# A change to a kernel

A Trainium2 kernel in Tile. Each change is traced through the code before it is run; then its result is given, and at the end why.

## The inputs

From the reference program:

~~~python
D_MODEL = 1024
BATCH = 1
SEQ = 512
DEPTH = 1
DEC_BATCH = 1
DEC_SEQ = 2048
PAST_LEN = 128
HEAD_DIM = 64
DIFF_HEADS = D_MODEL // (4 * HEAD_DIM)
DIFF_VDIM = 2 * HEAD_DIM
DIFF_WIDTH = DIFF_HEADS * DIFF_VDIM
SWA_HEADS = D_MODEL // (2 * HEAD_DIM)
SWA_KV_HEADS = SWA_HEADS // 4
SWA_GROUP = SWA_HEADS // SWA_KV_HEADS
SWA_WIDTH = SWA_HEADS * HEAD_DIM
MIX_WIDTH = DIFF_WIDTH + SWA_WIDTH
WINDOW = 128
BLOCK = 128
QBLOCK = 128
N_EXPERTS = 16
EXPERT_FF = 1024
CAPACITY_FACTOR = 2
ROPE_THETA = 10000.0
EPS = 1e-6
W_DQ = DIFF_HEADS * 2 * HEAD_DIM
W_DK = DIFF_HEADS * 2 * HEAD_DIM
W_DV = DIFF_WIDTH
W_SQ = SWA_HEADS * HEAD_DIM
W_SK = SWA_KV_HEADS * HEAD_DIM
W_SV = SWA_KV_HEADS * HEAD_DIM
IN_WIDTH = W_DQ + W_DK + W_DV + W_SQ + W_SK + W_SV
kernel_name = "hymba_diff_band_gqa_expert_choice_encoder"
_drawn_inputs = setup_inputs
def setup_inputs(seed: int = 0) -> dict:
    key = jax.random.key(seed)
    ks = jax.random.split(key, 24)
    f32 = jnp.float32
    nrm = lambda k, shape, s: jax.random.normal(k, shape, f32) * s
    gain = lambda k, shape: 1.0 + 0.05 * jax.random.normal(k, shape, f32)
    return {
        "x_prompt": nrm(ks[0], (BATCH, SEQ, D_MODEL), 1.0),
        "x_sample": nrm(ks[1], (DEC_BATCH, DEC_SEQ, D_MODEL), 1.0),
        "attn_norm": gain(ks[2], (DEPTH, D_MODEL)),
        "w_in": nrm(ks[3], (DEPTH, D_MODEL, IN_WIDTH), D_MODEL ** -0.5),
        "diff_q_norm": gain(ks[4], (DEPTH, HEAD_DIM)),
        "diff_k_norm": gain(ks[5], (DEPTH, HEAD_DIM)),
        "lambda_q1": nrm(ks[6], (DEPTH, HEAD_DIM), 0.1),
        "lambda_k1": nrm(ks[7], (DEPTH, HEAD_DIM), 0.1),
        "lambda_q2": nrm(ks[8], (DEPTH, HEAD_DIM), 0.1),
        "lambda_k2": nrm(ks[9], (DEPTH, HEAD_DIM), 0.1),
        "diff_subln": gain(ks[10], (DEPTH, DIFF_VDIM)),
        "swa_q_norm": gain(ks[11], (DEPTH, HEAD_DIM)),
        "swa_k_norm": gain(ks[12], (DEPTH, HEAD_DIM)),
        "swa_sink": nrm(ks[13], (DEPTH, SWA_HEADS), 0.5),
        "w_out": nrm(ks[14], (DEPTH, MIX_WIDTH, D_MODEL), MIX_WIDTH ** -0.5),
        "ffn_norm": gain(ks[15], (DEPTH, D_MODEL)),
        "w_router": nrm(ks[16], (DEPTH, D_MODEL, N_EXPERTS), D_MODEL ** -0.5),
        "w_gate": nrm(ks[17], (DEPTH, N_EXPERTS, D_MODEL, EXPERT_FF), D_MODEL ** -0.5),
        "w_up": nrm(ks[18], (DEPTH, N_EXPERTS, D_MODEL, EXPERT_FF), D_MODEL ** -0.5),
        "w_down": nrm(ks[19], (DEPTH, N_EXPERTS, EXPERT_FF, D_MODEL), EXPERT_FF ** -0.5),
    }
def setup_inputs(seed=0):
    import zlib
    import numpy as np
    out = dict(_drawn_inputs(seed))
    spreads = {}
    factors = {'lambda_q1': 87.24,
     'lambda_k2': 100.924,
     'swa_q_norm': 6.672,
     'swa_k_norm': 8.0,
     'swa_sink': 8.0,
     'lambda_k1': 3.313}
    for name, (base, spread) in spreads.items():
        noise = np.random.default_rng([zlib.crc32(name.encode()), seed]).standard_normal(out[name].shape)
        drawn = base * np.exp(spread * noise) if base else spread * noise
        out[name] = __import__('jax').numpy.asarray(drawn.astype(out[name].dtype))
    for name, factor in factors.items():
        out[name] = (out[name] * factor).astype(out[name].dtype)
    return out
~~~

## The kernel

This version passes the check below. Parts that the changes do not touch are left out, as marked.

~~~python
import math
from contextlib import ExitStack
import concourse.bass as bass
import concourse.tile as tile
from concourse import mybir
from concourse.masks import make_identity
F32 = mybir.dt.float32
F32R = mybir.dt.float32r
BF = mybir.dt.bfloat16
I32 = mybir.dt.int32
AF = mybir.ActivationFunctionType
OP = mybir.AluOpType
AX = mybir.AxisListType.X
PSUM = bass.MemoryType.PSUM
DRAM = bass.MemoryType.DRAM
P = 128
D = 1024
KD = D // P
HD = 64
NS, NP = 16, 4
NB = NS + NP
T = NB * P
HEADS = 4
E = 16
CS, CP = 256, 64
NTOK = CS + CP
FF = 1024
SCALE = 1.0 / math.sqrt(HD)
# ... lines 29 to 34 stand in the diff
    def pool(stack, name, bufs=1, space=None, side=None):
        if space is DRAM:
            return stack.enter_context(tc.tile_pool(name=name, bufs=bufs, space=space))
        kw = {} if space is None else {"space": space}
        if side is not None:
            kw["side"] = side
        return stack.enter_context(tc.tile_pool(name=name, bufs=bufs, reuse_waits="tile", **kw))
    with ctx:
        cst = pool(ctx, "cst")
        keep = pool(ctx, "keep")
        dram = pool(ctx, "dram", space=DRAM)
        ctx.enter_context(tc.manual_schedule())
        q_d = dram.tile([HEADS, 2, P, T], F32, name="q_d")
        k_d = dram.tile([HEADS, 2, P, T], F32, name="k_d")
        v_d = dram.tile([T, 512], F32, name="v_d")
        do_d = dram.tile([T, 512], F32, name="do_d")
        so_d = dram.tile([512, T], F32, name="so_d")
        n2s_d = dram.tile([NS * P, D], F32, name="n2s_d")
        n2p_d = dram.tile([NP * P, D], F32, name="n2p_d")
        rstd_all = keep.tile([P, NB], F32, name="rstd_all")
        epsx_all = keep.tile([P, NB], F32, name="epsx_all")
        attn_g = cst.tile([P, KD], F32, name="attn_g")
        ident = cst.tile([P, P], F32, name="ident")
# ... lines 58 to 60 left out
        subln8 = cst.tile([P, 2 * HD], F32, name="subln8")
        nsink = cst.tile([P, 8], F32, name="nsink")
        neglam = cst.tile([P, 1], F32, name="neglam")
        iota_s = cst.tile([P, CS], BF, name="iota_s")
        iota_p = cst.tile([P, 2 * CP], BF, name="iota_p")
        pid_i = cst.tile([P, NS], I32, name="pid_i")
        bid_i = cst.tile([P, NS], I32, name="bid_i")
# ... lines 68 to 70 left out
        def pow_mhalf(out, in_, n):
            nc.gpsimd.tensor_tensor(out, in_, nhalf[:, :n], op=OP.pow)
        def split_w(hi, lo, raw, gain=None):
            if gain is None:
                nc.scalar.activation(hi, raw, AF.Copy)
                nc.vector.tensor_sub(lo, raw, hi.bitcast(F32))
            else:
                nc.scalar.activation(hi, raw, AF.Copy, scale=gain)
                nc.vector.scalar_tensor_tensor(lo, raw, gain, hi.bitcast(F32), op0=OP.mult, op1=OP.subtract)
# ... lines 80 to 83 left out
        def posblk(b):
            return b if b < NS else b - NS
        with ExitStack() as st:
            wp1 = pool(st, "wA1")
            wpv = pool(st, "wAv")
            wp0 = pool(st, "wA0")
            xrp = pool(st, "xrA", 2)
            xsp = pool(st, "xsA", 2)
            one = pool(st, "oneA", 1)
            wk = pool(st, "wkA", 2)
# ... lines 94 to 96 left out
            ps = pool(st, "psA", 2, PSUM)
            ps1 = pool(st, "psA1", 1, PSUM)
# ... lines 99 to 102 left out
            def x_tiles(p=None):
                return [(p or xsp).tile([P, KD, P], F32R, name=f"x{c}", bufs=1 if p else 2) for c in "hl"]
            def split_x(xr, eng=nc.vector, p=None):
                xh, xl = x_tiles(p)
                nc.scalar.activation(xh, xr, AF.Copy)
# ... lines 108 to 113 left out
            def stats(b, xt):
                s = wk.tile([P, 2], F32, name="xstat")
                nc.scalar.activation(xt, xt, AF.Square, accum_out=s[:, 0:1])
# ... lines 117 to 141 left out
            def squares(z, n):
                sq = wk.tile([P, 512], F32, name="sq")
                nc.scalar.activation(sq[:, :n], z, AF.Square)
                return sq
            def rope_1(z, G, tab, b, sq_first=True):
                n = G * HD
                if sq_first:
                    sq = squares(z, n)
                gc, gs = tab
                pb = posblk(b)
                t1 = (wk.tile([P, 512], F32, name="t1") if G == 8 else smp.tile([P, P], F32, name="t1k", bufs=2))
                t2 = wk.tile([P, 512], F32, name="t2")
# ... lines 154 to 161 left out
                if not sq_first:
                    sq = squares(z, n)
                return t1, sq, G, b
            def rope_2(r):
                t1, sq, G, b = r
                n = G * HD
                ss = wk.tile([P, 8], F32, name="ss")
# ... lines 169 to 175 left out
            def rope_b(r, eng=nc.vector):
                t1, f, G = r
                v = t1[:, :G * HD].rearrange("p (g d) -> p g d", d=HD)
                eng.tensor_tensor(v, v, f[:, :G, None].to_broadcast([P, G, HD]), op=OP.mult)
            def split_pairs(pk, q, n):
                for h in range(n):
                    nc.tensor.transpose(pk[:, h, :], q[:, h * P:(h + 1) * P], ident)
                hl = wk.tile([P, HEADS, 2, P], F32R, name="hl")
# ... lines 184 to 186 left out
            def store_pairs(dst, q, b):
                pk = ps1.tile([P, HEADS, P], F32, name="pk", tag="pk")
                hl = split_pairs(pk, q, HEADS)
# ... lines 190 to 195 left out
            def proj(z, xhl, w, n=512, at=None):
                for k in range(KD):
                    mm_k(z, xhl, w, k, n)
                    if at is not None:
                        at(k)
# ... lines 201 to 219 left out
            Z, R, X = {}, {}, {}
# ... lines 221 to 276 left out
            wv = new_w(wpv, "wv")
            RING = 4
            SQ, SV, SM, RK, RQ, M8 = {}, {}, {}, {}, {}, {}
            for b in range(3, NB):
                end = b == NB - 1
# ... lines 282 to 299 left out
                if end:
                    wq = new_w(wp0, "w0")
# ... lines 302 to 318 left out
            wkv = [[t[:, s, k] for k in range(KD)] for s in range(2)]
# ... lines 320 to 322 left out
            def values(b, z):
                v = wk.tile([P, 512], F32, name="vv", tag="vv")
                nc.scalar.activation(v, z, AF.Copy, scale=rstd_all[:, b:b + 1])
                nc.sync.dma_start(v_d[b * P:(b + 1) * P, :], v)
# ... lines 327 to 361 left out
            def store_k(b):
                t1, f, G = RK[b]
                kd = smp.tile([P, 2, 2, HD], F32, name="kd", bufs=2)
# ... lines 365 to 367 left out
            def store_k2(b):
                pk = ps1.tile([P, HEADS, P], F32, name="pk", tag="pk")
                for g in range(2):
                    nc.tensor.transpose(pk[:, g, :], RK[b][:, g].rearrange("p r d -> p (r d)"), ident)
                sl = b % RING
                tok = slice(sl * P, (sl + 1) * P)
                nc.scalar.activation(skT[:, :, 0, tok], pk[:, :2], AF.Copy)
                nc.vector.tensor_sub(skT[:, :, 1, tok], pk[:, :2], skT[:, :, 0, tok].bitcast(F32))
                if sl < 2:
                    nc.sync.dma_start(skT[:, :, :, (sl + RING) * P:(sl + RING + 1) * P].bitcast(F32),
                                      skT[:, :, :, tok].bitcast(F32))
            def store_q(b):
                pk = ps1.tile([P, HEADS, P], F32, name="pk", tag="pk")
                for p in range(HEADS):
                    nc.tensor.transpose(pk[:, p, :], RQ[b][0][:, p * P:(p + 1) * P], ident)
                qs = sq2 if b % 2 else smp.tile([P, HEADS, 2, P], F32R, name="sqs", bufs=1)
                half = [slice(r * HD, (r + 1) * HD) for r in range(2)]
                for r in range(2):
                    nc.scalar.activation(qs[half[r], :, r], pk[half[r]], AF.Copy)
                for r in range(2):
                    nc.vector.tensor_sub(qs[half[1 - r], :, r], pk[half[r]], qs[half[r], :, r].bitcast(F32))
                SQ[b] = qs.rearrange("p h r t -> p (h r) t")
            def window(b):
                first, last = (0, NS - 1) if b < NS else (NS, NB - 1)
                lo_b, hi_b = max(b - 1, first), min(b + 1, last)
                return lo_b, hi_b - lo_b + 1
            def band_s(b, h):
                lo_b, nk = window(b)
                m0 = P if lo_b == b else 0
                keys = slice(lo_b % RING * P, (lo_b % RING + nk) * P)
# ... lines 398 to 402 left out
                nc.tensor.matmul(s[:, :w], SQ[b][:, h, :], skT[:, g, 0, keys], start=True, stop=False)
                nc.tensor.matmul(s[:, :w], SQ[b][:, h, :], skT[:, g, 1, keys], start=False, stop=True)
                sm = SM[b, h] = smp.tile([P, 3 * P], F32, name="sm", bufs=7)
                nc.vector.tensor_tensor_reduce(sm[:, :w], s[:, :w], mask3[:, m0:m0 + w], scale=1.0,
                                               scalar=NEG, op0=OP.add, op1=OP.max, accum_out=M8[b][:, 4, h:h + 1])
            def band_p(b, c):
                m8 = M8[b]
                hs = slice(2 * c, 2 * c + 2)
                nc.vector.scalar_tensor_tensor(m8[:, 0, hs], m8[:, 4, hs], -SCALE, nsink[:, hs], op0=OP.mult, op1=OP.min)
                nc.vector.tensor_sub(m8[:, 1, hs], m8[:, 0, hs], nsink[:, hs])
            def band_e(b, h):
                w = window(b)[1] * P
                m8 = M8[b]
                sm = SM[b, h]
                nc.scalar.activation(sm[:, :w], sm[:, :w], AF.Exp, bias=m8[:, 0, h:h + 1], scale=SCALE,
                                     accum_out=m8[:, 2, h:h + 1])
                if h % 2:
                    nc.scalar.activation(m8[:, 1, h - 1:h + 1], m8[:, 1, h - 1:h + 1], AF.Exp)
            def band_n(b, c):
                w = window(b)[1] * P
                m8 = M8[b]
                hs = slice(2 * c, 2 * c + 2)
                nc.vector.tensor_add(m8[:, 2, hs], m8[:, 2, hs], m8[:, 1, hs])
                nc.vector.reciprocal(m8[:, 3, hs], m8[:, 2, hs])
                for i in range(2 * c, 2 * c + 2):
                    sm = SM[b, i]
                    nc.gpsimd.tensor_scalar(sm[:, :w], sm[:, :w], m8[:, 3, i:i + 1], 1.0, op0=OP.mult, op1=OP.mult)
            PO, PT = {}, {}
            def band_t(b, h):
                nk = window(b)[1]
                c, i = divmod(h, 2)
                if i == 0:
                    PT[b, c] = ptp.tile([P, 2, 3, 2, P], F32R, name="pt")
                pt = PT[b, c]
                p = ps.tile([P, 3, P], F32, name="bt")
                sm = SM.pop((b, h))
                for j in range(nk):
                    nc.tensor.transpose(p[:, j, :], sm[:, j * P:(j + 1) * P], ident)
                nc.scalar.activation(pt[:, 0, :nk, i], p[:, :nk], AF.Copy)
                nc.vector.tensor_sub(pt[:, 1, :nk, i], p[:, :nk], pt[:, 0, :nk, i].bitcast(F32))
            def band_v(b, c):
                lo_b, nk = window(b)
                g = c // 2
                pt = PT.pop((b, c))
                if c % 2 == 0:
                    PO[b, g] = ps1.tile([P, 2, 2, P], F32, name="po", tag="po")
                n = 0
                for j in range(nk):
                    for s in range(2):
                        nc.tensor.matmul(PO[b, g][:, c % 2], SV[lo_b + j][:, g], pt[:, s, j],
# ... lines 453 to 459 stand in the diff
                nc.gpsimd.dma_start(so_d[g * 4 * HD:(g + 1) * 4 * HD, b * P:(b + 1) * P].rearrange("(i d) t -> d i t", d=HD),
                                    o[:HD])
            def kv_post(b, z):
                r1 = rope_1(z[:, :128], 2, tab_k, b, False)
                v = smp.tile([P, 2, 2, HD], F32R, name="sv", bufs=5)
                zv = z[:, 128:256].rearrange("p (g d) -> p g d", g=2)
                nc.scalar.activation(v[:, :, 0], zv, AF.Copy, scale=rstd_all[:, b:b + 1])
                return r1, v, zv
            def kv_post2(b, r1, v, zv):
                nc.vector.scalar_tensor_tensor(v[:, :, 1], zv, rstd_all[:, b:b + 1], v[:, :, 0].bitcast(F32),
                                               op0=OP.mult, op1=OP.subtract)
                SV[b] = v.rearrange("p g s d -> p g (s d)")
                RK[b] = rope_2(r1)
            def rope_q(b, r1):
                RQ[b] = rope_2(r1)
            def next_x(b, i):
                if i == 0:
                    X[b] = x_tiles()
                k = slice(2 * i, 2 * i + 2)
                xh, xl = X[b]
                nc.scalar.activation(xh[:, k], xr[b][:, k], AF.Copy)
                nc.gpsimd.tensor_sub(xl[:, k], xr[b][:, k], xh[:, k].bitcast(F32))
            events = []
            clock = [0]
            def at(dt, f, *args):
                events.append((clock[0] + dt, len(events), f, args))
            def tick(dt):
                clock[0] += dt
                while True:
                    due = [e for e in events if e[2] is not None and e[0] <= clock[0]]
                    if not due:
                        return
# ... lines 492 to 514 stand in the diff
                    t = 5 * h
                    at(t + 1, band_s, b, h)
                    if h % 2:
                        at(t + 1, band_p, b, h // 2)
                        at(t + 3, band_e, b, h - 1)
                        at(t + 7, band_e, b, h)
                        at(t + 11, band_n, b, h // 2)
                    at(t + 30, band_t, b, h)
                    if h % 2:
                        at(t + 38, band_v, b, h // 2)
                    if h % 4 == 3:
                        at(t + 40, band_o, b, h // 4)
            store_pairs(q_d, R[NB - 1, 0][0], NB - 1)
            part_q(0)
            rope_b(R[NB - 1, 1])
            store_pairs(k_d, R[NB - 1, 1][0], NB - 1)
            part_k(0)
            for i in range(4):
                next_x(1, i)
            xr[2] = load_xr(2)
            late_consts()
            for b in range(1, NB):
                if b + 2 < NB:
                    xr[b + 2] = load_xr(b + 2)
                if b + 1 < NB:
                    for i in range(4):
# ... lines 541 to 743 stand in the diff
        slotp = keep.tile([P, NP, E], F32, name="slotp")
        auxs = keep.tile([P, NS, E, 5], BF, name="auxs")
        auxp = keep.tile([P, NP, E, 5], BF, name="auxp")
        wsp = pool(ctx, "wsE", 3)
        tk = pool(ctx, "topk")
        pst = pool(ctx, "psT", 1, PSUM)
        def choose(aff, slot, nb, C, bits, nm):
            wk, ps = tk, pst
            nj = (1 << bits) - 1
            th = wk.tile([P, E], I32, name="th" + nm, bufs=1)
            cand = wk.tile([P, nj, E], I32, name="cand" + nm, bufs=1)
            cmp = wk.tile([P, nj, nb, E], BF, name="cmp" + nm, bufs=1)
            t = wk.tile([P, nj, E], F32, name="t" + nm, bufs=1)
            r = wk.tile([P, E], I32, name="r" + nm, bufs=1)
            nc.vector.memset(th, 0)
            bit = 30
            while bit:
# ... lines 761 to 764 left out
                if nb > nj:
                    for j in range(nj):
                        nc.vector.tensor_tensor(cmp[:, j], aff, cf[:, j, None, :].to_broadcast([P, nb, E]), op=OP.is_ge)
                else:
                    for b in range(nb):
# ... lines 770 to 773 left out
                for b in range(nb):
                    nc.tensor.matmul(cv, ones, cmp[:, :, b, :], start=(b == 0), stop=(b == nb - 1))
                nc.vector.tensor_scalar(t, cv, float(C), float(1 << bit), op0=OP.is_ge, op1=OP.mult)
                with nc.allow_low_precision(reason="sums of at most seven equal powers of two are exact"):
                    nc.vector.tensor_reduce(r, t.rearrange("p j e -> p e j"), axis=AX, op=OP.add)
                nc.vector.tensor_tensor(th, th, r, op=OP.bitwise_or)
            thb = th.bitcast(F32)[:, None, :].to_broadcast([P, nb, E])
            m = wk.tile([P, 2, nb, E], BF, name="gteq" + nm, bufs=1)
# ... lines 782 to 784 left out
            n = 2 * nb * E
            s0 = wk.tile([P, 2, nb, E], F32, name="s0" + nm, bufs=1)
# ... lines 787 to 789 left out
            run = [wk.tile([P, 2, nb, E], F32, name=f"run{i}" + nm, bufs=1) for i in range(2)]
            nc.vector.tensor_copy(run[0], tot_v)
            st, cur = 1, 0
            while st < nb:
                x, y = run[cur], run[1 - cur]
                nc.vector.tensor_tensor(y[:, :, st:], x[:, :, st:], x[:, :, :nb - st], op=OP.add)
                nc.vector.tensor_copy(y[:, :, :st], x[:, :, :st])
                st, cur = 2 * st, 1 - cur
            incl = run[cur]
# ... lines 799 to 804 left out
            nc.vector.tensor_tensor(s0[:, 1], s0[:, 1], incl[:, 0, nb - 1, None, :].to_broadcast([P, nb, E]), op=OP.add)
            for s in range(2):
                nc.vector.scalar_tensor_tensor(s0[:, s], s0[:, s], -4096.0, m[:, s], op0=OP.add, op1=OP.mult)
            nc.vector.scalar_tensor_tensor(slot, s0[:, 0], 4096.0, s0[:, 1], op0=OP.add, op1=OP.add)
            yield
        def gate_parts(aff, aux, nb, nm):
            nc.vector.tensor_copy(aux[:, :, :, 0], pid_i[:, :nb, None].to_broadcast([P, nb, E]))
            nc.vector.tensor_copy(aux[:, :, :, 1], bid_i[:, :nb, None].to_broadcast([P, nb, E]))
            r = tk.tile([P, nb, E], F32, name="gres" + nm, bufs=1)
# ... lines 814 to 819 left out
        for e in range(E):
            chunks += [a["w_gu"][e, f] for f in range(FF // P)]
            chunks += [a["w_dn"][e, half, q] for half in range(2) for q in range(2)]
        state = {"load": 0, "split": 0, "raw": {}, "w": {}}
        def w_load():
            i = state["load"]
# ... lines 826 to 838 left out
        with ExitStack() as st:
# ... lines 840 to 848 left out
            def load_mx(b):
                tok = slice(b * P, (b + 1) * P)
# ... lines 851 to 857 left out
            def split_m(mx):
                hi = wk.tile([P, KD, P], F32R, name="mth")
                lo = wk.tile([P, KD, P], F32R, name="mtl")
                pt = ps.tile([P, KD, P], F32, name="dpt", bufs=2)
# ... lines 862 to 866 left out
            def split_n(src):
                pt = ps.tile([P, KD, P], F32, name="dpt", bufs=2)
# ... lines 869 to 899 left out
            def router(b):
                out, n2d, r, aff = where(b)
                nh, nl = NT_[b]
                pr = ps.tile([P, 512], F32, name="dr")
# ... lines 904 to 909 left out
                sm = wk.tile([P, 4], F32, name="dsm")
# ... lines 911 to 981 left out
        with ExitStack() as st:
# ... lines 983 to 997 left out
            def pick(x):
# ... lines 999 to 1001 left out
                for gi in range(3):
                    nb = NS if gi < 2 else NP
# ... lines 1004 to 1021 left out
            def turn(x, k):
# ... lines 1023 to 1025 left out
                pt = ps.tile([P, 512], F32, name="pt", bufs=1)
# ... lines 1027 to 1086 left out
            X = []
# ... lines 1088 to 1095 left out
            for e in range(E):
# ... lines 1097 to 1099 left out
                x.hl = xp.tile([P, KD, 2 * P], F32R, name="hl", bufs=1)
# ... lines 1101 to 1155 left out
~~~

## The check

Each version is built for the chip and then run in the instruction-level simulator with its race detector on. The run must end, and the outputs must be finite and agree with the reference within bounds. A version can fail by a data race, a semaphore race, a deadlock, NaN or inf, wrong values, a read of memory that it has not written, or a refusal by the build. The simulator fills memory that was never written with NaN and refuses most reads of bytes that still belong to an earlier tile. Tile gives a tile its slot at its first write; tiles of one tag take their slots in the order in which the code first writes them, while other ready work may be reordered; a deadlock over slots is found when the kernel is built.

## Change 1, to the kernel above

~~~diff
--- before.py
+++ after.py
@@ -29,6 +29,62 @@
 EPS = 1e-6
 LAM_INIT = 0.8 - 0.6 * math.exp(-0.3 * 0)
 NEG = -1e30
+class Plan:
+    def __init__(s):
+        s.ops, s.last, s.readers, s.rings = [], {}, {}, {}
+    def op(s, turn, engine, length, f, *args, r=(), w=(), ring=None):
+        i = len(s.ops)
+        deps = {s.last[k] for k in [*r, *w] if k in s.last}
+        for k in w:
+            deps |= s.readers.pop(k, set())
+            s.last[k] = i
+        for name, n, key in [] if ring is None else ring if isinstance(ring, list) else [ring]:
+            keys = s.rings.setdefault(name, [])
+            if keys:
+                deps.add(keys[-1][1][0])
+            if len(keys) >= n:
+                deps |= set(keys[-n][1])
+            keys.append((key, []))
+        for k in r:
+            s.readers.setdefault(k, set()).add(i)
+        for keys in s.rings.values():
+            for key, users in keys:
+                if key in r or key in w:
+                    users.append(i)
+        s.ops.append((engine, length, f, args, deps - {i}, turn))
+        return i
+    def run(s):
+        n = len(s.ops)
+        after = [[] for _ in range(n)]
+        left = [len(o[4]) for o in s.ops]
+        for i, o in enumerate(s.ops):
+            for d in o[4]:
+                after[d].append(i)
+        free, wait, ready = {}, {}, [0.0] * n
+        for i in range(n):
+            if not left[i]:
+                wait.setdefault(s.ops[i][0], []).append(i)
+        order = []
+        for _ in range(n):
+            best = None
+            for e, c in wait.items():
+                if c:
+                    t = max(free.get(e, 0.0), min(ready[i] for i in c))
+                    turn, i = min((s.ops[i][5], i) for i in c if ready[i] <= t)
+                    if best is None or (t, turn, i) < best[:3]:
+                        best = t, turn, i, e
+            t, _, i, e = best
+            wait[e].remove(i)
+            order.append((t, i))
+            end = free[e] = t + s.ops[i][1]
+            for j in after[i]:
+                lat = 0.0 if s.ops[j][0] == e else 0.2 if e == "pe" else 0.1
+                ready[j] = max(ready[j], end + lat)
+                left[j] -= 1
+                if not left[j]:
+                    wait.setdefault(s.ops[j][0], []).append(j)
+        for t, i in sorted(order):
+            s.ops[i][2](*s.ops[i][3])
 def hybrid_encoder_kernel(tc, a, out_s, out_p):
     nc = tc.nc
     ctx = ExitStack()
@@ -453,7 +509,7 @@
                                          start=(n == 0), stop=(n == 2 * nk - 1))
                         n += 1
             def band_o(b, g):
-                o = wk.tile([P, 4, P], F32, name="bo", tag="vv")
+                o = wk.tile([P, 4, P], F32, name="bo", tag="vv" if b < NB - 1 else "t2")
                 po = PO[b, g].rearrange("p c i t -> p (c i) t")
                 nc.scalar.activation(o[:HD], po[HD:], AF.Copy)
                 nc.vector.tensor_add(o[:HD], o[:HD], po[:HD])
@@ -492,23 +548,23 @@
                     e = min(due, key=lambda e: e[:2])
                     events[e[1]] = (e[0], e[1], None, None)
                     e[2](*e[3])
-            def part_k(b):
+            def part_k(b, dt=1):
                 zk = zt()
-                proj(zk[:, :256], X[b], wkv, 256, lambda k: tick(1))
+                proj(zk[:, :256], X[b], wkv, 256, lambda k: tick(dt))
                 kv = kv_post(b, zk)
                 at(3, kv_post2, b, *kv)
                 at(14, store_k, b)
                 at(22, store_k2, b)
-            def part_q(b):
+            def part_q(b, dt=2):
                 z = zt()
-                proj(z, X[b], wq, 512, lambda k: tick(2))
+                proj(z, X[b], wq, 512, lambda k: tick(dt))
                 r1 = rope_1(z, 8, tab_q, b, False)
                 at(10, rope_q, b, r1)
                 at(14, lambda: rope_b(RQ[b], nc.gpsimd))
                 at(34, store_q, b)
-            def part_v(b):
+            def part_v(b, dt=2):
                 z = zt()
-                proj(z, X[b], wv, 512, lambda k: tick(2))
+                proj(z, X[b], wv, 512, lambda k: tick(dt))
                 values(b, z)
             def band(b):
                 for h in range(8):
@@ -541,203 +597,233 @@
                         at(4 + 8 * i, next_x, b + 1, i)
                 if b >= 2:
                     band(b - 2)
-                part_k(b)
-                part_q(b)
-                part_v(b)
+                if b < NB - 2:
+                    part_k(b)
+                    part_q(b)
+                    part_v(b)
+                else:
+                    part_k(b, 2)
+                    part_q(b, 3)
             for b in range(NB - 2, NB):
                 band(b)
-                tick(40)
+                part_v(b, 5)
             tick(100)
         wrw = pool(ctx, "wrE", 2, side="right")
         with ExitStack() as st:
-            pp = pool(st, "pC", 2)
-            wk = pool(st, "wkC", 3)
-            kp = pool(st, "kC", 2)
+            pp = pool(st, "pC", 3)
+            kp1 = pool(st, "kC1")
+            kp0 = pool(st, "kC0")
+            qp = pool(st, "qC", 4)
+            vp = pool(st, "vC", 2)
+            wk = pool(st, "wkC", 6)
             pss = pool(st, "psC", 3, PSUM)
             ps1 = pool(st, "psC1", 1, PSUM)
-            def load_heads(heads, b0, nb):
-                n = nb * P
-                tok = slice(b0 * P, b0 * P + n)
-                t = kp.tile([P, 14336], F32R, name="kqv")
-                per = 7 * n
-                res = []
-                for i, h in enumerate(heads):
-                    u = t[:, i * per:(i + 1) * per]
-                    kd = u[:, :4 * n].rearrange("p (c s n) -> p c s n", c=2, s=2)
-                    qd = u[:, 4 * n:6 * n].rearrange("p (c n) -> p c n", c=2)
-                    vd = u[:, 6 * n:].bitcast(F32).rearrange("p (b d) -> p b d", d=P)
+            keys, values, queries = {}, {}, {}
+            def load_k(t, src):
+                for r in range(2):
                     for c in range(2):
-                        for s in range(2):
-                            nc.sync.dma_start(qd[s * HD:(s + 1) * HD, c, :].bitcast(F32),
-                                              q_d[h, s, c * HD:(c + 1) * HD, tok])
-                            src = k_d[h, s, c * HD:(c + 1) * HD, tok]
-                            nc.sync.dma_start(kd[:64, c, s, :].bitcast(F32), src)
-                            nc.sync.dma_start(kd[64:, c, s, :].bitcast(F32), src)
-                    nc.sync.dma_start(vd, v_d[tok, h * P:(h + 1) * P].rearrange("(b p) d -> p b d", p=P))
-                    res.append((kd, qd, vd))
-                return res
+                        nc.sync.dma_start(t[r * HD:(r + 1) * HD, c].bitcast(F32), src[:, c])
+            def load_keys(h):
+                k = (kp1 if h % 2 else kp0).tile([P, 2, 2, NS * P], F32R, name="kd")
+                load_k(k, k_d[h, :, :, :NS * P].rearrange("s (c d) t -> d c s t", d=HD))
+                keys[h] = k
+            def load_values(h):
+                v = vp.tile([P, NS, P], F32, name="vd")
+                nc.sync.dma_start(v, v_d[:NS * P, h * P:(h + 1) * P].rearrange("(b p) d -> p b d", p=P))
+                values[h] = v
+            def load_queries(h, i):
+                q = queries[h, i] = qp.tile([P, 2, 4 * P], F32R, name="qd")
+                for s in range(2):
+                    nc.sync.dma_start(q[s * HD:(s + 1) * HD].bitcast(F32),
+                                      q_d[h, s, :, 4 * i * P:4 * (i + 1) * P].rearrange("(c d) t -> d c t", d=HD))
+            def load_prompt_keys():
+                k = kp1.tile([P, 2, 2 * HEADS, NP * P], F32R, name="kd")
+                load_k(k, k_d[:, :, :, NS * P:].rearrange("h s (c d) t -> d c (h s) t", d=HD))
+                keys["p"] = k
+            def load_prompt_values():
+                v = vp.tile([P, NP, HEADS * P], F32, name="vd")
+                nc.sync.dma_start(v, v_d[NS * P:, :].rearrange("(b p) d -> p b d", p=P))
+                values["p"] = v
+            VW = 768
             class Unit:
-                def __init__(u, data, h, b0, nb, i):
-                    u.kd, u.qd, u.vd = data
-                    u.h, u.b0, u.nb, u.i = h, b0, nb, i
-                    u.n = nb * P
-                    u.pr = [pp.tile([P, NS * P], F32, name="p0", bufs=3), pp.tile([P, NS * P], F32, name="p1")]
-                    u.S, u.sm, u.nm, u.mx = {}, {}, {}, {}
-                    u.r = wk.tile([P, 2], F32, name="cr")
+                small = False
+                def __init__(u, n, h, i):
+                    u.n, u.h, u.i, u.nb = n, h, i, NP if u.small else NS
+                    u.S = {}
+                def keys(u, c, hl, k0):
+                    return keys[u.h][:, c, hl, k0:k0 + 512]
+                def values(u, kb):
+                    return values[u.h][:, kb, :]
                 def qk(u, s, c, k0):
+                    q = queries[u.h, (NS if u.small else u.i) // 4][:, c, u.i % 4 * P:(u.i % 4 + 1) * P]
                     for hl in range(2):
-                        nc.tensor.matmul(s, u.qd[:, c, u.i * P:(u.i + 1) * P], u.kd[:, c, hl, k0:k0 + 512],
-                                         start=(hl == 0), stop=(hl == 1))
+                        nc.tensor.matmul(s, q, u.keys(c, hl, k0), start=(hl == 0), stop=(hl == 1))
                 def q(u, j):
                     c, half = divmod(j, 2)
-                    s = pss.tile([P, 1024], F32, name="s")
+                    s = u.S[j] = pss.tile([P, 1024], F32, name="s")
                     for jj in range(2):
                         u.qk(s[:, jj * 512:(jj + 1) * 512], c, half * 1024 + jj * 512)
+                def m(u, j):
+                    if j == 0:
+                        u.mx = wk.tile([P, 2, 3], F32, name="cmx")
+                    m = u.mx[:, j // 2]
+                    nc.vector.tensor_reduce(m[:, j % 2:j % 2 + 1], u.S[j], axis=AX, op=OP.max)
+                    if j % 2:
+                        nc.vector.tensor_scalar(m[:, 2:], m[:, 0:1], m[:, 1:2], -SCALE, op0=OP.max, op1=OP.mult)
+                def exp(u, j):
+                    c, half = divmod(j, 2)
+                    if j == 0:
+                        u.pr = {}
+                        u.sm = wk.tile([P, 2, 2], F32, name="csum")
                     if half == 0:
-                        u.mx[c] = wk.tile([P, 2], F32, name="cmx")
-                    nc.vector.tensor_reduce(u.mx[c][:, half:half + 1], s, axis=AX, op=OP.max)
-                    u.S[j] = s
-                    if half:
-                        u.nm[c] = wk.tile([P, 1], F32, name="nm")
-                        nc.vector.tensor_scalar(u.nm[c], u.mx[c][:, 0:1], u.mx[c][:, 1:2], -SCALE, op0=OP.max, op1=OP.mult)
-                def exp(u, c, half):
-                    if half == 0:
-                        u.sm[c] = wk.tile([P, 2], F32, name="csum")
-                    nc.scalar.activation(u.pr[c][:, half * 1024:(half + 1) * 1024], u.S[2 * c + half], AF.Exp,
-                                         bias=u.nm[c], scale=SCALE, accum_out=u.sm[c][:, half:half + 1])
-                def q_small(u):
-                    s = pss.tile([P, 2, 512], F32, name="s")
-                    for c in range(2):
-                        u.qk(s[:, c], c, 0)
-                    mx = wk.tile([P, 2], F32, name="cmx")
-                    nc.vector.tensor_reduce(mx, s, axis=AX, op=OP.max)
-                    nc.vector.tensor_scalar(mx, mx, -SCALE, None, op0=OP.mult)
-                    sm = wk.tile([P, 2], F32, name="csum")
-                    for c in range(2):
-                        nc.scalar.activation(u.pr[c][:, :512], s[:, c], AF.Exp, bias=mx[:, c:c + 1], scale=SCALE,
-                                             accum_out=sm[:, c:c + 1])
-                    u.sm = sm
-                def combine(u):
-                    p0, p1 = u.pr
-                    if u.nb == NS:
-                        for c in range(2):
-                            nc.vector.tensor_add(u.sm[c][:, 0:1], u.sm[c][:, 0:1], u.sm[c][:, 1:2])
-                            nc.vector.reciprocal(u.r[:, c:c + 1], u.sm[c][:, 0:1])
-                        parts = [(slice(0, 1024), True), (slice(1024, 2048), False)]
+                        u.pr[c] = pp.tile([P, NS * P], F32, name=f"p{c}")
+                    nc.scalar.activation(u.pr[c][:, half * 1024:(half + 1) * 1024], u.S.pop(j), AF.Exp,
+                                         bias=u.mx[:, c, 2:], scale=SCALE, accum_out=u.sm[:, c, half:half + 1])
+                def sums(u):
+                    u.r = wk.tile([P, 2], F32, name="cr")
+                    nc.vector.tensor_add(u.r, u.sm[:, :, 0], u.sm[:, :, 1])
+                    u.ratio()
+                def ratio(u):
+                    u.rs = wk.tile([P, 2], F32, name="crs")
+                    nc.vector.reciprocal(u.rs, u.r)
+                    nc.vector.scalar_tensor_tensor(u.r[:, 1:2], u.r[:, 0:1], neglam, u.rs[:, 1:2], op0=OP.mult, op1=OP.mult)
+                def combine_v(u):
+                    p0, p1 = (u.pr[c] if u.small else u.pr[c][:, :VW] for c in range(2))
+                    nc.vector.scalar_tensor_tensor(p0, p1, u.r[:, 1:2], p0, op0=OP.mult, op1=OP.add)
+                def combine_p(u, i):
+                    p0, p1 = (u.pr[c] if u.small else u.pr[c][:, VW:] for c in range(2))
+                    if i == 0:
+                        nc.gpsimd.tensor_scalar(p1, p1, u.r[:, 1:2], 1.0, op0=OP.mult, op1=OP.mult)
                     else:
-                        nc.vector.reciprocal(u.r, u.sm)
-                        parts = [(slice(0, 512), True)]
-                    r0, r1 = u.r[:, 0:1], u.r[:, 1:2]
-                    nc.vector.tensor_mul(r1, r1, neglam)
-                    for sl, dve in parts:
-                        nc.gpsimd.tensor_scalar(p1[:, sl], p1[:, sl], r1, 1.0, op0=OP.mult, op1=OP.mult)
-                        if not dve:
-                            nc.gpsimd.tensor_scalar(p0[:, sl], p0[:, sl], r0, 1.0, op0=OP.mult, op1=OP.mult)
-                            nc.gpsimd.tensor_tensor(p0[:, sl], p0[:, sl], p1[:, sl], op=OP.add)
-                def combine_v(u):
-                    p0, p1 = u.pr
-                    w = 1024 if u.nb == NS else 512
-                    nc.vector.scalar_tensor_tensor(p0[:, :w], p0[:, :w], u.r[:, 0:1], p1[:, :w], op0=OP.mult, op1=OP.add)
+                        nc.gpsimd.tensor_tensor(p0, p0, p1, op=OP.add)
                 def t(u, g):
-                    if g == 0:
-                        u.aT = pp.tile([P, NS, P], F32, name="aT", bufs=3)
-                    pt = ps1.tile([P, 4, P], F32, name="cpt")
+                    u.pt = ps1.tile([P, 4, P], F32, name="cpt")
                     for j in range(4):
                         kb = 4 * g + j
-                        nc.tensor.transpose(pt[:, j, :], u.pr[0][:, kb * P:(kb + 1) * P], ident)
-                    nc.scalar.activation(u.aT[:, 4 * g:4 * g + 4, :], pt, AF.Copy)
+                        nc.tensor.transpose(u.pt[:, j, :], u.pr[0][:, kb * P:(kb + 1) * P], ident)
+                def tc(u, g):
+                    if g == 0:
+                        u.aT = pp.tile([P, NS, P], F32, name="aT", bufs=2)
+                    nc.scalar.activation(u.aT[:, 4 * g:4 * g + 4, :], u.pt, AF.Copy)
                 def pv(u, g):
                     if g == 0:
                         u.po = ps1.tile([P, P], F32, name="cpo")
                     for j in range(4):
                         kb = 4 * g + j
-                        nc.tensor.matmul(u.po, u.aT[:, kb, :], u.vd[:, kb, :], start=(kb == 0), stop=(kb == u.nb - 1))
-                def fin(u):
-                    u.o = wk.tile([P, P], F32, name="co")
-                    nc.vector.tensor_copy(u.o, u.po)
-                def fin2(u):
-                    sq = wk.tile([P, P], F32, name="csq")
-                    ss = u.ss = wk.tile([P, 3], F32, name="css")
-                    nc.scalar.activation(sq, u.o, AF.Square, accum_out=ss[:, 0:1])
-                    nc.vector.tensor_scalar(ss[:, 1:2], ss[:, 0:1], 1.0 / P, EPS, op0=OP.mult, op1=OP.add)
-                    pow_mhalf(ss[:, 2:3], ss[:, 1:2], 1)
-                def fin3(u):
-                    nc.vector.scalar_tensor_tensor(u.o, u.o, u.ss[:, 2:3], subln8, op0=OP.mult, op1=OP.mult)
-                    b = u.b0 + u.i
+                        nc.tensor.matmul(u.po, u.aT[:, kb, :], u.values(kb), start=(kb == 0), stop=(kb == u.nb - 1))
+                def fin(u, i):
+                    if i == 0:
+                        u.o = wk.tile([P, P], F32, name="co")
+                        nc.vector.tensor_scalar(u.o, u.po, u.rs[:, 0:1], None, op0=OP.mult)
+                    elif i == 1:
+                        u.ss = wk.tile([P, 3], F32, name="css")
+                        nc.scalar.activation(wk.tile([P, P], F32, name="csq", bufs=2), u.o, AF.Square,
+                                             accum_out=u.ss[:, 0:1])
+                    elif i == 2:
+                        nc.vector.tensor_scalar(u.ss[:, 1:2], u.ss[:, 0:1], 1.0 / P, EPS, op0=OP.mult, op1=OP.add)
+                    elif i == 3:
+                        pow_mhalf(u.ss[:, 2:3], u.ss[:, 1:2], 1)
+                    else:
+                        nc.vector.scalar_tensor_tensor(u.o, u.o, u.ss[:, 2:3], subln8, op0=OP.mult, op1=OP.mult)
+                def store(u, late):
+                    b = u.i + (NS if u.small else 0)
+                    (nc.gpsimd if late else nc.sync).dma_start(do_d[b * P:(b + 1) * P, u.h * P:(u.h + 1) * P], u.o)
+                def plan(u, pl):
+                    k, q = ("k", u.h), ("q", u.h, u.i // 4)
+                    op = lambda kind, *a, **kw: pl.op(u.n + TURN[kind], *a, **kw)
+                    s, m, p, r = ([(u, x, j) for j in range(4)] for x in "smpr")
+                    for c in range(2):
+                        for j in range(2 * c, 2 * c + 2):
+                            op(f"q{j}", "pe", 0.87, u.q, j, r=[k, q], w=[s[j]], ring=("s", 3, s[j]))
+                            op(f"m{j}", "dve", 1.15 + 0.25 * (j % 2), u.m, j, r=[s[j]] + m[:j], w=[m[j]])
+                        for j in range(2 * c, 2 * c + 2):
+                            op(f"e{j}", "act", 1.1, u.exp, j, r=[s[j], m[2 * c], m[2 * c + 1]] + p[:j], w=[p[j]],
+                               ring=None if j % 2 else (f"p{c}", 3, p[j]))
+                    op("r", "dve", 0.5, u.sums, r=p, w=[r[0]])
+                    op("v", "dve", 0.95, u.combine_v, r=[r[0], p[2], p[3]], w=[p[0]])
+                    op("c", "pool", 1.8, u.combine_p, 0, r=[r[0]], w=[p[2], p[3]])
+                    op("c", "pool", 2.9, u.combine_p, 1, r=[p[2], p[3]], w=[p[1]])
+                    u.plan_out(op, ("v", u.h), p)
+                def plan_out(u, op, v, p):
+                    t, a, o, f = (u, "t"), (u, "a"), (u, "o"), (u, "f")
+                    for g in range(u.nb // 4):
+                        op(f"t{g}", "pe", 0.44, u.t, g, r=p[:1] if g == 0 else p[:2], w=[t], ring=("t", 1, t))
+                        op(f"a{g}", "act", 0.5, u.tc, g, r=[t], w=[(a, g)], ring=None if g else ("a", 2, (a, g)))
+                        op(f"o{g}", "pe", 0.87, u.pv, g, r=[(a, g), (a, 0), v], w=[o], ring=None if g else ("o", 1, o))
+                    for i, (e, d) in enumerate((("dve", 0.27), ("act", 0.3), ("dve", 0.13), ("pool", 0.5), ("dve", 0.27))):
+                        op("f", e, d, u.fin, i, r=[o] if i == 0 else [], w=[f])
                     late = u.h == HEADS - 1 and u.i >= u.nb - 4
-                    (nc.gpsimd if late else nc.sync).dma_start(do_d[b * P:(b + 1) * P, u.h * P:(u.h + 1) * P], u.o)
-            heads_p = load_heads(range(HEADS), NS, NP)
-            seq = [(NS, NP, h, i) for h in range(HEADS) for i in range(NP)]
-            U = {}
-            for n in range(len(seq) + 3):
-                if n == 0:
-                    head_s = load_heads([0], 0, NS)
-                if n < len(seq):
-                    b0, nb, h, i = seq[n]
-                    U[n] = Unit(heads_p[h], h, b0, nb, i)
-                    U[n].q_small()
-                if 0 <= n - 3:
-                    U[n - 3].pv(0)
-                if 0 <= n - 2 < len(seq):
-                    U[n - 2].t(0)
-                if 0 <= n - 1 < len(seq):
-                    U[n - 1].combine_v()
-                if 0 <= n - 3:
-                    U[n - 3].fin()
-                    U[n - 3].fin2()
-                    U[n - 3].fin3()
-                if n < len(seq):
-                    U[n].combine()
-            seq = [(h, i) for h in range(HEADS) for i in range(NS)]
-            U = {}
-            for n in range(len(seq) + 3):
-                u = None
-                if n < len(seq):
-                    h, i = seq[n]
-                    if i == 0:
-                        hd = head_s[0]
-                    if i == 2 and h + 1 < HEADS:
-                        head_s = load_heads([h + 1], 0, NS)
-                    u = U[n] = Unit(hd, h, 0, NS, i)
-                v = U.get(n - 2)
-                w = U.get(n - 1)
-                x = U.get(n - 3)
-                if u:
-                    u.q(0)
-                if w:
-                    w.exp(1, 0)
-                if x:
-                    x.fin2()
-                if v:
-                    v.t(1)
-                    v.pv(0)
-                if w:
-                    w.exp(1, 1)
-                    w.combine()
-                if u:
-                    u.q(1)
-                if x:
-                    x.fin3()
-                if v:
-                    v.t(2)
-                    v.pv(1)
-                if u:
-                    u.exp(0, 0)
-                    u.q(2)
-                if v:
-                    v.t(3)
-                    v.pv(2)
-                if u:
-                    u.exp(0, 1)
-                if w:
-                    w.combine_v()
-                if u:
-                    u.q(3)
-                if v:
-                    v.pv(3)
-                    v.fin()
-                if w:
-                    w.t(0)
+                    op("f", "pool" if late else "sp", 1.1 if late else 0.1, u.store, late, r=[f])
+            class Prompt(Unit):
+                small = True
+                def q(u):
+                    u.S = pss.tile([P, 2, 512], F32, name="s", tag="s")
+                    for c in range(2):
+                        u.qk(u.S[:, c], c, 0)
+                def m(u):
+                    u.mx = wk.tile([P, 2], F32, name="pmx")
+                    nc.vector.tensor_reduce(u.mx, u.S, axis=AX, op=OP.max)
+                    nc.vector.tensor_scalar(u.mx, u.mx, -SCALE, None, op0=OP.mult)
+                def keys(u, c, hl, k0):
+                    return keys["p"][:, c, 2 * u.h + hl]
+                def values(u, kb):
+                    return values["p"][:, kb, u.h * P:(u.h + 1) * P]
+                def exp(u):
+                    u.pr = [pp.tile([P, NS * P], F32, name=f"p{c}")[:, :NP * P] for c in range(2)]
+                    u.r = wk.tile([P, 2], F32, name="cr")
+                    for c in range(2):
+                        nc.scalar.activation(u.pr[c], u.S[:, c], AF.Exp, bias=u.mx[:, c:c + 1], scale=SCALE,
+                                             accum_out=u.r[:, c:c + 1])
+                def plan(u, pl):
+                    s, m, p = (u, "s"), (u, "m"), (u, "p")
+                    op = lambda kind, *a, **kw: pl.op(u.n, *a, **kw)
+                    op("q", "pe", 0.87, u.q, r=["kp", ("q", u.h, NS // 4)], w=[s], ring=("s", 3, s))
+                    op("m", "dve", 1.3, u.m, r=[s], w=[m])
+                    op("e", "act", 1.2, u.exp, r=[s, m], w=[p], ring=[("p0", 3, p), ("p1", 3, p)])
+                    op("r", "dve", 0.35, u.ratio, w=[p])
+                    if u.i % 2:
+                        op("c", "pool", 0.75, u.combine_p, 0, w=[p])
+                        op("c", "pool", 1.2, u.combine_p, 1, w=[p])
+                    else:
+                        op("v", "dve", 0.7, u.combine_v, w=[p])
+                    u.plan_out(op, "vp", [p])
+            TURN = dict(a0=-0.01, a1=-0.49, a2=0.61, a3=0.45, c=-1.42, e0=2.6, e1=2.66, e2=-0.18, e3=-0.49, f=-0.45, m0=0.03, m1=-3.4, m2=3.71, m3=1.29, o0=3.18, o1=1.34, o2=7.13, o3=1.53, q0=0.59, q1=1.65, q2=1.38, q3=-2.66, r=-0.28, t0=2.07, t1=-1.63, t2=1.25, t3=0.21, v=0.48)
+            pl = Plan()
+            def plan_queries(h, i):
+                pl.op(-1, "load", 2, load_queries, h, i, w=[("q", h, i)], ring=("qd", 4, ("q", h, i)))
+            def plan_keys(h):
+                pl.op(-1, "load", 20, load_keys, h, w=[("k", h)], ring=(f"kd{h % 2}", 1, ("k", h)))
+            def plan_values(h):
+                pl.op(-1, "load", 5, load_values, h, w=[("v", h)], ring=("vd", 2, ("v", h)))
+            pl.op(-1, "load", 8, load_prompt_keys, w=["kp"], ring=("kd1", 1, "kp"))
+            plan_queries(0, NS // 4)
+            plan_queries(1, NS // 4)
+            pl.op(-1, "load", 4, load_prompt_values, w=["vp"], ring=("vd", 2, "vp"))
+            plan_queries(2, NS // 4)
+            plan_queries(3, NS // 4)
+            plan_keys(0)
+            stream = [(h, i) for h in range(HEADS) for i in range(NS // 4)]
+            n = 0
+            for h in range(HEADS):
+                for i in range(NP):
+                    Prompt(n, h, i).plan(pl)
+                    n += 1
+                if stream and h:
+                    plan_queries(*stream.pop(0))
+            plan_values(0)
+            plan_keys(1)
+            plan_queries(*stream.pop(0))
+            for h in range(HEADS):
+                for i in range(NS):
+                    Unit(n, h, i).plan(pl)
+                    n += 1
+                    if i % 4 == 3 and stream:
+                        plan_queries(*stream.pop(0))
+                    if i == 3 and h + 1 < HEADS:
+                        if h:
+                            plan_keys(h + 1)
+                        plan_values(h + 1)
+            pl.run()
         affs = keep.tile([P, NS, E], F32, name="affs")
         affp = keep.tile([P, NP, E], F32, name="affp")
         slots = keep.tile([P, NS, E], F32, name="slots")
~~~

### Trace

1. Hunks in order.
- `Plan` is new: a list scheduler that sorts callables by simulated start time.
- `band_o`: tag `vv`, or `t2` for block 19.
- `part_k/q/v`: tick size becomes a parameter.
- Main loop: blocks 18 and 19 run K at 2 ticks and Q at 3, and `part_v` moves to the two tail bands at 5 ticks.
- Section C pools: `pC` 3, `kC1`, `kC0`, `qC` 4, `vC` 2, `wkC` 6. PSUM is unchanged: `s` 3 × 4 KiB, `cpt`, `cpo`.
- Loaders for whole-head keys, values and query quarters; `Unit` and `Prompt` with `plan`; then the plan calls and `pl.run()`.

2. Tag `t2`. `bo` is `[P, 4, P]` F32 = 2048 B and `t2` is `[P, 512]` F32 = 2048 B. The allocation, the activation, the add and the DMA sit in one `band_o` call, so the slot cannot be held open across later code.

3. Timing of blocks 18 and 19. The usual loop is 8+16+16 = 40 ticks; the new one is 16+24 = 40, and each tail `part_v(b, 5)` is 40. Events run in time order inside `tick`, so a larger step does not reorder them. `next_x(19)` falls at 4, 12, 20 and 28 of loop 18, before `part_k(19)`. X[18] and X[19] must now live to the tail: two slots per name, and no `next_x(20)` exists because of `if b + 1 < NB`. X[17] ended in `part_v(17)`.

4. Do keys and queries arrive before the bands that use them? `store_k2(18)` is at 16+22 = 38 of loop 18; `band(17)` starts in loop 19. `store_k2(19)` is at 38 of loop 19; `band(18)` starts after 40. `store_q(18)` is at 40+34 = 74, tick 34 of loop 19, before `band(18)`. `store_q(19)` is at tick 34 of the first tail phase, before `band(19)` at 40.

Overwrites: `sqs` last held SQ[16], read by `band_s` until tick 36 of loop 18. `sq2` held SQ[17], read until tick 36 of loop 19. Both end before the new writes. Block 18 goes to `skT` slot 2 over block 14, and block 19 to slot 3 over 15; bands 15 and 14, their last readers, are finished by then.

5. Other rings of section A. `sv` has 5: v(19), at tick 16 of loop 19, reuses block 14, last read by `band_v(15)` at 73, tick 33 of loop 18. `kv_post2` is due 3 ticks after `part_k`, met at the first `tick(3)` of `part_q`, before a third z is requested. All `band(19)` work ends by 75 after its start, inside 40+100 ticks. The body of `zt` is left out.

6. Rebinding: `keys, values, queries = {}, {}, {}` replaces the function `values`. Its last call is `part_v(19, 5)`, before section C. Methods named `keys`, `values` and `tc` live in class scope, so `keys[u.h]` inside a method resolves to the enclosing dict.

7. Space. `kd` 32+32 KiB, `qd` 4×4, `vd` 2×8, `p0` and `p1` 3×8 each, `aT` 2×8: 160 KiB, plus `co` 3, `csq` 1 and small tiles. The old set was 112 KiB of `kqv` plus 64 of `pp`, so it shrinks. PSUM is 6+1+1 banks.

8. Loader shapes. `load_k`: destination `t[r*HD:(r+1)*HD, c]` is [64, 2, 2048] and `src[:, c]` is the same; hi and lo stay on the `s` axis and both halves are duplicated. Prompt: `(h s)` gives eight planes of 512, read at `2 * u.h + hl`. Queries put hi on partitions 0–63 and lo on 64–127, as the old loads did. The prompt quarter is index 4, tokens 2048–2559. All match.

9. Is the emitted order topological? A successor starts at or after `end` of each predecessor, and every length is positive, so sorting on `(t, i)` keeps dependencies. The ring user lists must be complete when a slot is claimed.
- `qd`: (0,0) is planned after head 1's prompts and replaces (0,4), whose readers are planned; (0,3) replaces (3,4) after all prompts; (1,0), after unit i=3, replaces (0,0).
- `kd1`: prompt keys, k1, then k3 planned at h=2. `kd0`: k2 planned at h=1. Prior heads are complete.
- `vd`: v1 replaces `vp`, v2 replaces v0.
Each claim also depends on the first user of the previous claim, so claims follow plan order.

10. Rings inside a unit. `s`: three tiles; q3 waits for q0's users, m0 and e0, and e0 needs only m0 and m1, so no cycle forms. `p0` users include every t, which read `p[:1]` or `p[:2]`; `p1` users include sums, v and both c. `t` repeats one key per group and waits for the preceding `tc`. `aT` key `(a, 0)` is read by every pv, so all four hold it. `o` waits for `fin` 0.

11. Tiles with no ring include `cmx`, `csum`, `cr`, `crs`, `co`, `css`, six each. Could a seventh be written in the code before an earlier one's last read? `cmx` is bounded by `s`, `csum` and `cr` by `p0`/`p1`. For `crs`, e0 of unit n+6 needs t3 of n+3, which needs a0 of n+3, hence o3 of n+1, hence `fin` 0 of n: closed for full units. `co` and `css` wait for `store`: the op lengths in the chain after `fin` 0 total about 1.3 (2.3 with a late store), and each engine picks the lowest turn, so unit n's steps precede those of n+6. PE alone needs about 8.7 per unit. No inversion follows.

12. Column split. `combine_v` covers 0–767, `combine_p` 768–2047. t0 reads 0–511, needing only v, which writes `p[0]`. t1 reads 512–1023 and lists `p[:2]`, so it waits for v and for `combine_p` 1. All exponentials precede both through sums, `r=p`. Prompt units use one engine for all 512 columns.

13. Arithmetic. `ratio`: rs = 1/sums, r1 = sum0 · neglam / sum1. p0 + p1·r1, multiplied by `u.rs[:, 0:1]` in `fin` 0, gives p0/sum0 + neglam·p1/sum1, the old combination. The prompt's `accum_out` writes both columns of `u.r` before `ratio` reads them.

14. Operands. Pool touches only SBUF tiles `p0`, `p1` and `ss`; `fin` 0 reads one PSUM tensor on VectorE. The Trainium skill's PSUM page bars GpSimd from PSUM and limits VectorE to one PSUM tensor input; both hold. Score matmuls are 512 columns, one bank each. The `TURN` table has every kind used: a, e, m, o, q and t with 0–3, plus c, f, r and v.

15. Weighing: no fault is met. The riskiest new access is t1's read of columns straddling the 768 split, closed by `r=p[:1] if g == 0 else p[:2]` together with `w=[p[1]]` on the Pool add. The remaining risk is a slot inversion in the tiles without rings, which turn priority and simulated durations keep away. The forecast is a pass.

Verdict before the run: it passes the check (chance of passing: 85 in 100).

### Result

The version passed the check.

## Why change 1 passed

A near version deadlocked:

~~~text
DeadlockException: Deadlock detected!
Tile co_8729 (needed by I-8730, InstTensorScalarPtr from kernel.py::713) is waiting for a slot of tag 'co' (without tag= or offset=, a tile's tag is its name) of pool 'wkC' (bufs=6); all of that tag's slots are held by co_8489, co_8539, co_8589, co_8625, co_8652, co_8685.
Tile cpo_8743 (needed by I-8744, InstMatmult from kernel.py::709) is waiting for a slot of tag 'cpo' (without tag= or offset=, a tile's tag is its name) of pool 'psC1' (bufs=1); all of that tag's slots are held by cpo_8708.
[cut]
~~~

From that version to this one (the hunks that bear on the fault; 3 others are left out):

~~~diff
--- before.py
+++ after.py
@@ -787,13 +791,13 @@
             pl = Plan()
             def plan_queries(h, i):
-                pl.op(-1, "sp", 2, load_queries, h, i, w=[("q", h, i)], ring=("qd", 4, ("q", h, i)))
+                pl.op(-1, "load", 2, load_queries, h, i, w=[("q", h, i)], ring=("qd", 4, ("q", h, i)))
             def plan_keys(h):
-                pl.op(-1, "sp", 20, load_keys, h, w=[("k", h)], ring=(f"kd{h % 2}", 1, ("k", h)))
+                pl.op(-1, "load", 20, load_keys, h, w=[("k", h)], ring=(f"kd{h % 2}", 1, ("k", h)))
             def plan_values(h):
-                pl.op(-1, "sp", 5, load_values, h, w=[("v", h)], ring=("vd", 2, ("v", h)))
-            pl.op(-1, "sp", 8, load_prompt_keys, w=["kp"], ring=("kd1", 1, "kp"))
+                pl.op(-1, "load", 5, load_values, h, w=[("v", h)], ring=("vd", 2, ("v", h)))
+            pl.op(-1, "load", 8, load_prompt_keys, w=["kp"], ring=("kd1", 1, "kp"))
             plan_queries(0, NS // 4)
             plan_queries(1, NS // 4)
-            pl.op(-1, "sp", 4, load_prompt_values, w=["vp"], ring=("vd", 2, "vp"))
+            pl.op(-1, "load", 4, load_prompt_values, w=["vp"], ring=("vd", 2, "vp"))
             plan_queries(2, NS // 4)
             plan_queries(3, NS // 4)
~~~

The easiest place to break is the `co` ring of six. `wk.tile([P, P], F32, name="co")` is first written by `fin` 0 and last read by `store`, yet no `ring=` in `Plan` ties the seventh `fin` 0 to the first `store`. Only simulated time keeps them apart.

The near version put every load on `"sp"`, the engine that also carries `op("f", "pool" if late else "sp", ..., u.store, ...)`. Loads have turn -1, so they win whenever ready. Those planned before the prompts take 8+2+2+4+2+2+20 = 40 units. The values load ends at 16, and a prompt needs about 2.67 units on `dve`, its busiest engine (3.02 with `combine_v`, 2.32 without), so some nine could finish between 16 and 40, while their stores were emitted only later.

The message fits: I-8730, an `InstTensorScalarPtr`, needs `co_8729` while six `co` tiles are held, and `cpo_8743` waits behind. That this was in the prompt units is likely; the message does not name the store.

This version gives loads the engine `"load"`, so a load no longer delays a store in the plan. Loads, and all stores but the late ones, still issue on `nc.sync`; in the printed hunk only the emission order changed. The rule, that tiles of one tag take slots in code order, comes from the checker, and the message agrees with it.

On a chip. No chip run of this version is shown, and a pass in the simulator leaves that open.

The trace in hindsight. Step 11 came nearest: it named `co` and `css` as bounded only by simulated time, and the result settles that doubt. It passed over the deciding string `"load"`. Its "each engine picks the lowest turn, so unit n's steps precede those of n+6" is false: the choice is among ops with `ready[i] <= t`, and o2 has turn n+7.13 while q3 of n+6 has n+3.34. Its "PE alone needs about 8.7 per unit" holds for full units (8.72); a prompt needs 2.18, six about 13. Step 10's "e0 needs only m0 and m1" is false: e0 also needs `s[0]` and a `p0` slot. Step 11's "`co` and `css` wait for `store`" is false for `css`, whose last read is `fin` 4. Step 4's "bands 15 and 14, their last readers" is false: `band(15)` is the last reader of both blocks 14 and 15, and it too is finished by then. Step 14's list of Pool tiles omits `u.r` and `nhalf`, which Pool also reads; both are in SBUF. Step 5 notes that the body of `zt` is left out.

To carry over. When a list scheduler emits kernel code, check each tag that has no ring for whether its last reader shares a simulated engine with long, higher-priority ops, counting the shortest units against the slot count.
